# A change to a kernel

A Trainium2 kernel in raw Bass. Each change is traced through the code before it is run; then its result is given, and at the end why.

## The inputs

From the reference program:

~~~python
D_MODEL = 1024
BATCH = 1
SEQ = 256
DEPTH = 1
CHUNK = 64
EXPAND = 2
E_A = EXPAND * D_MODEL // 2
E_B = EXPAND * D_MODEL // 2
A_GROUPS = 8
A_BLOCK = 128
B_GROUPS = 8
CONV_WIDTH = 31
PLE_DIM = 256
NORM_EPS = 1e-6
LN_EPS = 1e-5
N_IN = 3 * E_A + 3 * E_B + 2 * D_MODEL
SPLIT_IDX = [E_A, 2 * E_A, 3 * E_A, 3 * E_A + E_B, 3 * E_A + 2 * E_B,
             3 * E_A + 3 * E_B, 3 * E_A + 3 * E_B + D_MODEL]
HEAD_DIM = 64
N_HEADS_A = 8
N_HEADS_B = 8
D_A = N_HEADS_A * HEAD_DIM
D_B = N_HEADS_B * HEAD_DIM
N_IDX_HEADS = 8
IDX_DIM = 64
D_RNN = 512
N_RNN_BLOCKS = 8
RNN_BLOCK = D_RNN // N_RNN_BLOCKS
CONV_WIDTH_2 = 4
LRU_C = 8.0
D_FF = 4 * D_MODEL
MOBA_BLOCK = 256
MOBA_TOPK = 3
DSA_MAX_TOPK = 256
Q_BLOCK = 128
N_BUCKETS = 32
MAX_DISTANCE = 128
N_BRANCHES = 3
N_ATTN_HEADS = N_HEADS_A + N_HEADS_B
EPS = 1e-6
NEG = -1e30
D_IN = sum(IN_SPLITS)
IN_OFFSETS = tuple(int(o) for o in np.cumsum(IN_SPLITS)[:-1])
_drawn_inputs = setup_inputs
def setup_inputs(seed=0):
    out = dict(first_inputs(seed))
    for name, value in second_inputs(seed + 1).items():
        if name != "x":
            out[name + "_2"] = value
    return out
def setup_inputs(seed=0):
    import zlib
    import numpy as np
    out = dict(_drawn_inputs(seed))
    spreads = {}
    factors = {'b_in': 3.315,
     'a_ln_g': 3.936,
     'a_ln_b': 6.404,
     'b_conv_b': 4.24,
     'b_gn_g': 3.392,
     'b_gn_b': 6.577,
     'ple_norm_g': 9.977,
     'b_r_2': 8.0,
     'b_i_2': 7.289,
     'a_bs': 2.895}
    for name, (base, spread) in spreads.items():
        noise = np.random.default_rng([zlib.crc32(name.encode()), seed]).standard_normal(out[name].shape)
        drawn = base * np.exp(spread * noise) if base else spread * noise
        out[name] = __import__('jax').numpy.asarray(drawn.astype(out[name].dtype))
    for name, factor in factors.items():
        out[name] = (out[name] * factor).astype(out[name].dtype)
    return out
~~~

## The kernel

This version passes the check below. Parts that the changes do not touch are left out, as marked.

~~~python
import numpy as np
import concourse.bass as bass
from concourse import mybir
from contextlib import ExitStack
F32 = mybir.dt.float32
F32R = mybir.dt.float32r
ALU = mybir.AluOpType
ACT = mybir.ActivationFunctionType
P = 128
S = 256
D = 1024
KD = D // P
NR = S // P
# ... lines 14 to 16 left out
DH = 64
HEADS = 8
# ... lines 19 to 28 left out
UW = 2048
SLOTS = 3
LRU_C = 8.0
C_BIN, C_NORM, C_CONVB, C_GNG, C_GNB, C_PLE, C_FIN, C_MIX = 0, 64, 72, 80, 88, 96, 104, 112
# ... lines 33 to 46 left out
FIRST = {}
for _c, (_kind, _j) in enumerate(UNITS):
    if _j == 0:
        FIRST[_kind] = _c
# ... lines 51 to 55 left out
POOL_WORDS = 1024
# ... lines 57 to 78 left out
def block_program(nc, I, onehot, causal, scratch, out):
    ctx = ExitStack()
    with ctx:
# ... lines 82 to 90 left out
        b_hi, b_lo = sb("b_hi", [P, KD, S], F32R), sb("b_lo", [P, KD, S], F32R)
        c_hi, c_lo = sb("c_hi", [P, NT, S], F32R), sb("c_lo", [P, NT, S], F32R)
        xT = sb("xT", [P, KD, S])
        abc = sb("abc", [P, 3 * UW])
        x_rows = abc[:, 0:UW].rearrange("p (r n) -> p r n", r=NR)
        v_rows = x_rows
        mix = abc[:, 0:UW].rearrange("p (t s) -> p t s", t=KD)
        gate_a = mix
        xn = abc[:, UW:2 * UW].rearrange("p (t s) -> p t s", t=KD)
        u_act = abc[:, UW:2 * UW].rearrange("p (t s) -> p t s", t=KD)
        gate_b = u_act
        conv = abc[:, 2 * UW:3 * UW].rearrange("p (t s) -> p t s", t=KD)
        sq1 = conv
        gates2 = abc[:, :].rearrange("p (t s) -> p t s", t=3 * KD)
        xcc = abc[:, 0:1024].rearrange("p (t s) -> p t s", t=NT)
        lru_r = abc[:, 1024:2048].rearrange("p (t s) -> p t s", t=NT)
        lru_i = abc[:, 2048:3072].rearrange("p (t s) -> p t s", t=NT)
        lru_a = abc[:, 3072:4096].rearrange("p (t s) -> p t s", t=NT)
# ... lines 109 to 114 stand in the diff
        qi = reg_d[:, 0:1024].rearrange("p (t s) -> p t s", t=NT)
        ki = reg_d[:, 1024:1280]
        score = reg_d[:, 1280:1664]
        keep = reg_d[:, 1664:2048]
        z = [reg_d[:, 0:384], reg_d[:, 384:768]]
        reg_e = sb("reg_e", [P, UW])
# ... lines 121 to 126 left out
        heads_sb = reg_e[0:32, 1808:1808 + P]
        qa = reg_e[:, 0:1024].rearrange("p (t s) -> p t s", t=NT)
        ka = reg_e[:, 1024:2048].rearrange("p (t s) -> p t s", t=NT)
# ... lines 130 to 137 stand in the diff
        kb = reg_f[:, 1024:2048].rearrange("p (t s) -> p t s", t=NT)
        relu_t = [reg_f[:, 0:384], reg_f[:, 384:768]]
        reg_w = sb("reg_w", [P, UW])
# ... lines 141 to 145 left out
        fin_bc = reg_w[:, 0:1024]
# ... lines 147 to 157 left out
        ones_r = ones[:, :].bitcast(F32R)
# ... lines 159 to 170 left out
        r_col = sb("r_col", [P, NR])
        wi = sb("wi", [P, NR, HEADS])
        top8 = sb("top8", [P, NR, HEADS])
        ssq = sb("ssq", [P, NR])
        rinv = sb("rinv", [P, NR])
        rstd = sb("rstd", [P, NR])
        diag = tmp[:, 1, 0:S].rearrange("p (r n) -> p r n", r=NR)
        table_probe = sb("table_probe", [1, 1])
        bn = sb("bn", [P, NR, 4, 6])
        mv = sb("mv", [P, NR, 2])
# ... lines 181 to 186 stand in the diff
        rr = sb("rr", [P, 16, NR])
        sums = ctx.enter_context(nc.psum_tensor("sums", [P, 4, 512], F32))
        U = [sums[:, i, :] for i in range(SLOTS)]
        M = [ctx.enter_context(nc.psum_tensor(f"misc{i}", [P, 512], F32)) for i in range(4)] + [sums[:, 3, :]]
        names = """loaded0 loaded1 loaded2 wiT_ready wi_T wi_ready x_loaded0 x_loaded1 vec_loaded vec2_loaded early_loaded
            late_loaded consts hi_ready lo_ready multiplied act_drained dve_drained vchain achain
# ... lines 193 to 196 left out
            ya_lo yb_hi yb_lo mg_hi mg_lo x1_hi x1_lo sq_ready ms_ready r1_std gate_sig x2_ready
            b2_hi b2_lo sq12 ms2_ready s2_std s3_pre s3_std rb_ready rcol_T rcol_ready gfree dots
            relu_done sc_step bias_rows_T rv_ready heads_ready sq_summed y_mm pool_lo_ready scratch_stored
# ... lines 200 to 207 stand in the diff
        bias_reloaded = [sems["bias_reloaded0"], sems["bias_reloaded1"]]
        Sm = sems
        block = ctx.enter_context(nc.Block())
        def unit_words(c):
            kind = UNITS[c][0]
            return {"ple": 1024, "ple2": 1024}.get(kind, UW)
        def ring_view(ring, c):
            kind = UNITS[c][0]
            if kind == "ki":
                return ring[:, c % SLOTS, :].rearrange("p (k n) -> p k n", k=KD)[:, :, 0:DH + HEADS]
            return ring[:, c % SLOTS, 0:unit_words(c)]
        off1 = {"u": 0, "v": 1024, "za": 2048, "ab": 3072, "ag": 4096, "zb": 5120, "ga": 6144, "gb": 7168}
        off2 = {"qa": 0, "ka": 512, "va": 1024, "qb": 1536, "kb": 2048, "vb": 2560, "qi": 3072, "ki": 3584,
                "wi": 3648, "xc": 3656, "yc": 4168, "g2": 4680}
# ... lines 222 to 266 left out
        def _(sy):
# ... lines 268 to 270 left out
            def load(c):
                if c >= SLOTS:
                    sy.wait_ge(Sm["lo_ready"], lo_count(c - SLOTS))
                    if shared(c - SLOTS):
                        sy.wait_ge(Sm["pool_lo_ready"], pool_count(c - SLOTS))
# ... lines 276 to 283 left out
                sy.dma_start(dst, unit_source(c)).then_inc(loaded[c % SLOTS], 16)
            for c in range(LOOP0):
# ... lines 286 to 290 left out
                if c == 1:
                    sy.dma_start(ws_rows, I["a_ws"][0].rearrange("g i j -> i g j")).then_inc(Sm["early_loaded"], 16)
                    sy.dma_start(bs_bc, I["a_bs"][0].partition_broadcast(P)).then_inc(Sm["early_loaded"], 16)
                    sy.dma_start(bias_v, I["b_in"][:, 1024:2048]).then_inc(Sm["early_loaded"], 16)
                    sy.dma_start(p_rows, I["p"][0, 0].rearrange("(r p) k -> p r k", p=P)
                                 ).then_inc(Sm["early_loaded"], 16)
                if c == FIRST["pb"] + 1:
                    sy.wait_ge(Sm["yb_ready"], 4)
                    sy.dma_start(causal_sb, causal).then_inc(Sm["late_loaded"], 16)
                    sy.dma_start(onehot_sb, onehot).then_inc(Sm["late_loaded"], 16)
                    sy.dma_start(relb_sb, I["rel_bias_2"]).then_inc(Sm["late_loaded"], 16)
                    sy.wait_ge(Sm["gfree"], 1)
# ... lines 303 to 307 left out
                if c == FIRST["wo"]:
                    sy.wait_ge(Sm["pv_mm"], 2 * HEADS)
                    sy.dma_start(fin_bc, I["final_norm_g_2"].partition_broadcast(P)).then_inc(Sm["late_loaded"], 16)
                if c == FIRST["gate"]:
                    sy.wait_ge(Sm["rv_ready"], 2)
                    sy.dma_start(scratch, rv_sb.rearrange("p (a u) -> p a u", a=1).to_broadcast([P, P // COPIES, BW])
                                 ).then_inc(Sm["scratch_stored"], 16)
                    sy.wait_ge(Sm["scratch_stored"], 16)
                if c == FIRST["gate"] + 1:
                    load_bias(sy, 0)
                    load_bias(sy, 1)
            with sy.Fori(0, LOOP_PAIRS // PAIRS_A_TURN) as i:
                for q in range(PAIRS_A_TURN):
                    for half in range(2):
                        c = LOOP0 + 2 * q + half
                        sy.wait_ge(Sm["lo_ready"], 6 * i + lo_count(c - SLOTS))
                        if half == 0:
# ... lines 325 to 329 left out
                        sy.dma_start(dst, src).then_inc(loaded[c % SLOTS], 16)
            c = LOOP0 + 2 * LOOP_PAIRS
            sy.wait_ge(Sm["lo_ready"], lo_count(c - SLOTS))
# ... lines 333 to 339 stand in the diff
        @block.gpsimd
        def _(gp):
            for t, val in ((ident, 0.0), (ones, 1.0), (o128, 1.0 / P), (o1024, 1.0 / D)):
                gp.memset(t[:, :], val).then_inc(Sm["consts"], 1)
            gp.memset(sel_var[:, :, :], 0.0).then_inc(Sm["consts"], 1)
            gp.memset(sel_bc[:, :, :], 0.0).then_inc(Sm["consts"], 1)
            gp.wait_ge(Sm["consts"], 6)
            gp.affine_select(out=ident[:, :], in_=ident[:, :], compare_op=ALU.not_equal, fill=1.0, base=0,
                             pattern=[[-1, P]], channel_multiplier=1).then_inc(Sm["consts"], 1)
            gp.affine_select(out=sel_var[:, :, :], in_=sel_var[:, :, :], compare_op=ALU.not_equal, fill=1.0 / P,
                             base=0, pattern=[[1, NT], [-1, NT]], channel_multiplier=0).then_inc(Sm["consts"], 1)
# ... lines 351 to 356 stand in the diff
                    gp.memset(w_gates, 0.0).then_inc(Sm["gfree"], 1)
                if shared(c):
                    gp.wait_ge(Sm["hi_ready"], c + 1)
                    for w0 in (0, POOL_WORDS) if pool_alone(c) else (POOL_WORDS,):
                        cols = slice(w0, w0 + POOL_WORDS)
                        gp.tensor_tensor(wlo[:, c % SLOTS, cols], raw[:, c % SLOTS, cols],
                                         whi[:, c % SLOTS, cols].bitcast(F32), ALU.subtract
                                         ).then_inc(Sm["pool_lo_ready"], 1)
                if FIRST["out"] + 2 < c <= FIRST["out"] + 5:
                    n = c - FIRST["out"] - 2
                    gp.wait_ge(Sm["sq_ready"], n + 1)
                    if n > 1:
                        gp.wait_ge(Sm["sq_summed"], n - 1)
                    gp.tensor_tensor(sq1[:, 0:2, :], sq1[:, 0:2, :], sq1[:, 2 * n:2 * n + 2, :], ALU.add
# ... lines 371 to 374 left out
                if kind == "ag":
                    gp.wait_ge(Sm["act_drained"], c - 1)
# ... lines 377 to 381 left out
                elif kind == "za":
                    gp.wait_ge(Sm["act_drained"], c - 1)
                    gp.tensor_tensor(u_act[:, 2 * j:2 * j + 2, :], u_act[:, 2 * j:2 * j + 2, :],
                                     tmp[:, (8 + j) % 3, :].rearrange("p (t s) -> p t s", t=2), ALU.mult
                                     ).then_inc(Sm["u_gated"], 1)
            for n in range(1, 4):
                gp.wait_ge(Sm["sq1_done"], n + 1)
                if n > 1:
                    gp.wait_ge(Sm["sq1_summed"], n - 1)
                gp.tensor_tensor(sq1[:, 0:2, :], sq1[:, 0:2, :], sq1[:, 2 * n:2 * n + 2, :], ALU.add
                                 ).then_inc(Sm["sq1_summed"], 1)
                gp.wait_ge(Sm["sq2_done"], n + 1)
                if n > 1:
                    gp.wait_ge(Sm["sq2_summed"], n - 1)
                gp.tensor_tensor(sq2[:, 0:2, :], sq2[:, 0:2, :], sq2[:, 2 * n:2 * n + 2, :], ALU.add
                                 ).then_inc(Sm["sq2_summed"], 1)
            gp.wait_ge(Sm["km_ready"], 2)
            for h in range(HEADS):
                wait_bias(gp, h // 2)
                if h >= 2:
                    gp.wait_ge(Sm["z_ready"], h - 1)
                bt = bias_t[:, (h // 2) % 2, h % 2, :]
                gp.tensor_tensor(bkm[h % 2][:, 0:S], bt, keep[:, 0:S], ALU.add).then_inc(Sm["bkm_ready"], 1)
                gp.tensor_tensor(bkm[h % 2][:, S:S + P], bt[:, P:S], keep[:, S:S + P], ALU.add
                                 ).then_inc(Sm["bkm_ready"], 1)
                if h % 2:
                    pair = h // 2 + 2
                    gp.wait_ge(Sm["bkm_ready"], 2 * (h + 1))
                    load_bias(gp, pair)
            for pair in range(6, 8):
                gp.wait_ge(Sm["z_ready"], 2 * (pair - 1))
                load_bias(gp, pair)
        @block.scalar
        def _(act):
            chain = [0]
            def link(ins):
                chain[0] += 1
                ins.then_inc(Sm["achain"], 1)
                act.wait_ge(Sm["achain"], chain[0])
# ... lines 421 to 427 left out
            for r in range(NR):
                act.wait_ge(Sm[f"x_loaded{r}"], 16)
                act.activation(abc[:, 2 * UW + D * r:2 * UW + D * (r + 1)], x_rows[:, r, :], ACT.Square,
                               accum_out=ssq[:, r:r + 1]).then_inc(Sm["ssq_ready"], 1)
            act.wait_ge(Sm["rinv_ready"], 1)
            act.activation(rstd[:, :], rinv[:, :], ACT.Sqrt).then_inc(Sm["rstd_ready"], 1)
            hi(0)
            for k in range(KD):
                act.wait_ge(Sm["xn_ready"], k + 1)
                act.activation(a_hi[:, k, :], xn[:, k, :], ACT.Copy).then_inc(Sm["in_hi"], 1)
            hi(1)
            def drain_tiles(c, dst, func, col):
                act.wait_ge(Sm["multiplied"], c + 1)
                for n in range(2):
                    ins = act.activation(dst(n), U[c % SLOTS][:, S * n:S * n + S], func,
                                         bias=vec[:, col + n:col + n + 1])
# ... lines 444 to 447 left out
            def take_tmp():
# ... lines 449 to 452 left out
                elif n >= 11:
                    act.wait_ge(Sm["u_gated"], n - 10)
                return n % 3
            def gn_square(b):
                act.wait_ge(Sm["d_ready"], 2 * (b + 1))
                act.activation(gn_sq, conv[:, 4 * b:4 * b + 4, :], ACT.Square).then_inc(Sm["gsq_ready"], 1)
            def gn_std(b):
                act.wait_ge(Sm["gvar_ready"], b + 1)
                act.activation(gs, M[2][0:NT, 0:S], ACT.Sqrt, bias=LN_EPS).then_inc(Sm["gstd_ready"], 1)
            def gn_silu(b):
                act.wait_ge(Sm["hn_ready"], 2 * (b + 1))
                for t in range(4 * b, 4 * b + 4):
                    act.activation(conv[:, t, :], conv[:, t, :], ACT.Silu, bias=vec[:, C_GNB + t:C_GNB + t + 1],
                                   scale=vec[:, C_GNG + t:C_GNG + t + 1]).then_inc(Sm["silu_ready"], 1)
            for c in range(1, FIRST["pa"] + 1):
# ... lines 468 to 497 left out
                if c == 2:
                    act.wait_ge(Sm["pT_ready"], 1)
                    act.activation(c_hi[:, 0:2, :], M[4][:, :].rearrange("p (k s) -> p k s", k=2), ACT.Copy
# ... lines 501 to 506 stand in the diff
                        act.wait_ge(Sm["wsT_ready"], h + 1)
                        ins = act.activation(wsT[:, 4 * h:4 * h + 4, :],
                                             M[h][:, :].rearrange("p (g i) -> p g i", g=4), ACT.Copy)
                        ins.then_inc(Sm["wsT_sb"], 1)
                if c == FIRST["u"] + 1:
                    act.wait_ge(Sm["vvar_ready"], 1)
                    act.activation(rstd[:, :], rinv[:, :], ACT.Sqrt).then_inc(Sm["vstd_ready"], 1)
                if kind == "zb":
                    act.wait_ge(Sm["y_a"], j + 1)
                    act.activation(b_hi[:, 2 * j:2 * j + 2, :], mix[:, 2 * j:2 * j + 2, :], ACT.Copy
# ... lines 517 to 536 left out
            for j in range(4):
                hi(FIRST["pb"] + 2 + j)
                act.wait_ge(Sm["mg_added"], j + 1)
# ... lines 540 to 542 left out
            act.wait_ge(Sm["lam_abs"], 1)
            act.activation(sp[:, 1, :], sp[:, 0, :], ACT.Exp, scale=-1.0).then_inc(Sm["lam_exp"], 1)
# ... lines 545 to 556 left out
            act.activation(r3_bc[:, :], M[4][:, 0:S], ACT.Sqrt, bias=EPS).then_inc(Sm["r1_std"], 1)
# ... lines 558 to 561 left out
            for j in range(4):
# ... lines 563 to 569 left out
                act.activation(sq1[:, 2 * j:2 * j + 2, :], xT[:, 2 * j:2 * j + 2, :], ACT.Square
                               ).then_inc(Sm["sq1_done"], 1)
                for k in (2 * j, 2 * j + 1):
                    ins = act.activation(sq2[:, k, :], xT[:, k, :], ACT.Square, scale=vec[:, C_FIN + k:C_FIN + k + 1])
                ins.then_inc(Sm["sq2_done"], 1)
# ... lines 575 to 583 left out
            def exps(h):
                act.wait_ge(Sm["z_ready"], h + 1)
                for r, cols in ((1, slice(0, S)), (0, slice(S, S + P))):
                    act.activation(z[h % 2][:, cols], z[h % 2][:, cols], ACT.Exp, bias=nmx[:, h, r:r + 1],
                                   accum_out=rs[:, h, r:r + 1]).then_inc(Sm["exp_done"], 1)
# ... lines 589 to 597 left out
            for c in range(FIRST["qi"] + 1, FIRST["pc2"] + 1):
# ... lines 599 to 607 left out
                if c == LRU_AT + 1:
                    for t in range(NT):
                        act.wait_ge(Sm["ri_ready"], t + 1)
                        act.activation(lru_r[:, t, :], M[t][:, 0:S], ACT.Sigmoid, bias=vec2[:, D_BR + t:D_BR + t + 1])
                        act.activation(lru_i[:, t, :], M[t][:, S:2 * S], ACT.Sigmoid,
                                       bias=vec2[:, D_BI + t:D_BI + t + 1]).then_inc(Sm["ri_act"], 1)
# ... lines 614 to 645 left out
            for j in range(6):
                if j < 4:
                    hi(FIRST["pc2"] + 3 + j)
                if j >= 4:
                    for half in range(2):
                        n = 2 * (j - 4) + half
                        act.wait_ge(Sm["mg_added"], 4 + n + 1)
                        act.activation(b_hi[:, 2 * n:2 * n + 2, :], merged[:, 2 * n:2 * n + 2, :], ACT.Copy,
                                       scale=0.5).then_inc(Sm["m2_hi"], 1)
# ... lines 655 to 677 left out
            def hi_at(slot, count_loaded, count_mult):
                act.wait_ge(loaded[slot], count_loaded)
                act.wait_ge(Sm["multiplied"], count_mult)
                act.activation(whi[:, slot, :], raw[:, slot, :], ACT.Copy).then_inc(Sm["hi_ready"], 1)
            def loop_body(i, last=False):
                for q in range(PAIRS_A_TURN):
                    for half in range(2):
                        c = LOOP0 + 2 * q + half
                        n = c + 2
                        if not (last and n > LOOP0 + 6):
                            hi_at(n % SLOTS, 32 * i + 16 * (n // SLOTS + 1), 6 * i + (n - SLOTS + 1))
                        if half == 1:
                            act.wait_ge(Sm["multiplied"], 6 * i + c)
                            act.wait_ge(Sm["h_lo"], 3 * i + q + 1)
                            act.activation(tmp[:, 0, :].rearrange("p (t s) -> p t s", t=2), sums[:, 2:4, S:2 * S],
                                           ACT.Copy).then_inc(Sm["act_drained"], 1)
                            act.wait_ge(Sm["sq_up"], 3 * i + q + 2)
                            b = 2 * ((q + 1) % 3)
                            act.activation(b_hi[:, b:b + 2, :], tmp[:, 1, :].rearrange("p (t s) -> p t s", t=2),
                                           ACT.Copy).then_inc(Sm["h_hi"], 1)
            with act.Fori(0, LOOP_PAIRS // PAIRS_A_TURN - 1) as i:
                loop_body(i)
# ... lines 700 to 710 stand in the diff
            def link(ins):
                chain[0] += 1
                ins.then_inc(Sm["vchain"], 1)
                ve.wait_ge(Sm["vchain"], chain[0])
            def col(t, n):
                return t[:, n:n + 1]
            def lo(c):
# ... lines 718 to 720 left out
                dst, src, part = ring_view(wlo, c), ring_view(raw, c), ring_view(whi, c)
                if shared(c):
                    dst, src, part = (ap[:, 0:UW - POOL_WORDS] for ap in (dst, src, part))
                ve.tensor_tensor(dst, src, part.bitcast(F32), ALU.subtract).then_inc(Sm["lo_ready"], 1)
            def split_lo(dst, src, part, done):
                ve.tensor_tensor(dst, src, part.bitcast(F32), ALU.subtract).then_inc(Sm[done], 1)
# ... lines 727 to 760 left out
            def conv_taps(n):
                for _ in range(n):
# ... lines 763 to 773 left out
                    if k == 0:
                        ve.wait_ge(Sm["h_ready"], pair + 2)
                        ve.tensor_scalar(dst, h_pad[:, t, 0:S], col(w_conv, t), col(vec, C_CONVB + t),
                                         ALU.mult, ALU.add).then_inc(Sm["tap"], 1)
                    else:
                        ve.scalar_tensor_tensor(dst, h_pad[:, t, k:k + S], col(w_conv, k * KD + t), acc,
                                                ALU.mult, ALU.add).then_inc(Sm["tap"], 1)
# ... lines 781 to 871 left out
                ve.tensor_tensor(dst, two(U[c % SLOTS][:, :]), by, ALU.mult).then_inc(Sm["dve_drained"], 1)
# ... lines 873 to 900 left out
                ve.tensor_tensor(tiles, tiles, two(tmp[:, j % 3, :]), ALU.add).then_inc(Sm["mg_added"], 1)
# ... lines 902 to 908 left out
            ve.scalar_tensor_tensor(sp[:, 0, :], lam, -1.0, lam, ALU.mult, ALU.max).then_inc(Sm["lam_abs"], 1)
# ... lines 910 to 925 left out
                ve.tensor_scalar(sp[:, 7, :], sp[:, 6, :], -LRU_C, None, ALU.mult).then_inc(Sm["lam_ready"], 1)
# ... lines 927 to 933 left out
                ve.tensor_tensor(tiles, tiles, two(U[c % SLOTS][:, :]), ALU.add).then_inc(Sm["dve_drained"], 1)
# ... lines 935 to 959 left out
            for j in range(4):
# ... lines 961 to 973 left out
                ve.tensor_tensor(tiles, tiles, two(tmp[:, j % 3, :]), ALU.add).then_inc(Sm["x2_ready"], 1)
# ... lines 975 to 978 left out
            ve.tensor_tensor(r8_bc[:, :], M[0][:, 0:S], r8_bc[:, :], ALU.add).then_inc(Sm["s3_pre"], 1)
# ... lines 980 to 985 left out
            def score_step(h):
                ve.wait_ge(Sm["relu_done"], h + 1)
                for r, cols in ((1, slice(0, S)), (0, slice(S, S + P))):
# ... lines 989 to 992 left out
                    else:
                        ve.wait_ge(Sm["sc_step"], 2 * h - (r == 1))
                        ve.scalar_tensor_tensor(score[:, cols], relu_t[h % 2][:, cols], wi[:, r, h:h + 1],
                                                score[:, cols], ALU.mult, ALU.add).then_inc(Sm["sc_step"], 1)
            topk = [0]
            def top_rounds(n):
                for _ in range(n):
# ... lines 1000 to 1002 left out
                    for r, v in views:
                        ve.wait_ge(Sm["km_step"], 4 * i - (r == 1)) if i else ve.wait_ge(Sm["sc_step"], 18)
                        ve.max(top8[:, r, :], v).then_inc(Sm["km_step"], 1)
                    for r, v in views:
                        ve.wait_ge(Sm["km_step"], 4 * i + 2 - (r == 1))
                        ve.match_replace(v, top8[:, r, :], v, TAKEN).then_inc(Sm["km_step"], 1)
            def logits(h):
# ... lines 1010 to 1020 left out
                for r, cols, b in ((1, slice(0, S), b1), (0, slice(S, S + P), b0)):
                    ve.tensor_tensor_reduce(out=z[h % 2][:, cols], in0=M[h % 2][:, cols], in1=b, scale=1.0,
                                            scalar=-3.4e38, op0=ALU.add, op1=ALU.max, accum_out=mx[:, h, r:r + 1]
                                            ).then_inc(Sm["mx_ready"], 1)
                ve.wait_ge(Sm["mx_ready"], 2 * (h + 1))
                ve.tensor_scalar(nmx[:, h, :], mx[:, h, :], -1.0, None, ALU.mult).then_inc(Sm["z_ready"], 1)
            def normalise(h):
                ve.wait_ge(Sm["exp_done"], 2 * (h + 1))
                link(ve.reciprocal(rr[:, h, :], rs[:, h, :]))
                for r, cols in ((1, slice(0, S)), (0, slice(S, S + P))):
                    ve.tensor_scalar(z[h % 2][:, cols], z[h % 2][:, cols], rr[:, h, r:r + 1], None, ALU.mult
# ... lines 1032 to 1035 left out
            for c in range(FIRST["qi"] + 1, FIRST["pc2"] + 1):
                kind, j = UNITS[c - 1]
                lo(c + 2)
                d = c - 1
# ... lines 1040 to 1059 stand in the diff
                    drain(d, two(tmp[:, j, :]), bc)
                elif kind in ("kb", "ka", "qb", "qa"):
                    dst = {"kb": kb, "ka": ka, "qb": qb, "qa": qa}[kind]
                    if kind == "qa" and j == 0:
# ... lines 1064 to 1066 left out
                elif kind in ("vb", "va"):
                    dst = vb if kind == "vb" else va
                    ve.wait_ge(Sm["multiplied"], d + 1)
                    for r in range(NR):
                        ins = ve.tensor_scalar(dst[:, r, S * j:S * j + S], U[d % SLOTS][:, S * r:S * r + S],
                                               r_col[:, r:r + 1], None, ALU.mult)
# ... lines 1073 to 1079 left out
                if kind == "qi" and j == 1:
                    ve.wait_ge(Sm["s2_std"], 1)
                    link(ve.reciprocal(r2_bc[:, :], r2_bc[:, :]))
                    for k in range(KD):
                        ve.scalar_tensor_tensor(xT[:, k, :], xT[:, k, :], col(vec, C_FIN + k), r2_bc[:, :],
                                                ALU.mult, ALU.mult).then_inc(Sm["x3_ready"], 1)
# ... lines 1086 to 1088 left out
                if c == IDX_AT + 4:
                    for r, cols in ((1, slice(0, S)), (0, slice(S, S + P))):
                        ve.wait_ge(Sm["sc_step"], 16)
                        ve.wait_ge(Sm["late_loaded"], 16 * 7)
                        ve.scalar_tensor_tensor(score[:, cols], score[:, cols], IDX_SCALE, causal_sb[:, cols],
                                                ALU.mult, ALU.add).then_inc(Sm["sc_step"], 1)
                if kind == "xc" and j == 1:
                    ve.wait_ge(Sm["xcc_ready"], 1)
                    ve.wait_ge(Sm["dve_drained"], drained_count(d))
                    for k in range(TAPS2):
                        for t in range(NT):
# ... lines 1100 to 1103 left out
                            else:
                                ve.wait_ge(Sm["xcc_ready"], NT * (k - 1) + t + 2)
                                ve.scalar_tensor_tensor(xcc[:, t, :], xc[:, t, k:k + S],
                                                        col(vec2, D_CW2 + NT * k + t), xcc[:, t, :], ALU.mult,
                                                        ALU.add).then_inc(Sm["xcc_ready"], 1)
                if TOP_AT <= c < TOP_AT + 4:
                    top_rounds(KEEP // 8 // 4)
                if c == TOP_AT + 4:
                    ve.wait_ge(Sm["km_step"], 4 * (KEEP // 8))
# ... lines 1113 to 1145 left out
            for n in range(6):
# ... lines 1147 to 1162 left out
                if kind != "pc2":
                    for half in range(2):
                        t = 4 * j + 2 * half
                        tiles = merged[:, t:t + 2, :]
                        if half == 0:
                            ve.wait_ge(Sm["vchain"], chain[0])
# ... lines 1169 to 1173 left out
                        else:
                            ins.then_inc(Sm["mg_added"], 1)
                    if kind == "pa2":
                        for half in range(2):
                            t = 4 * j + 2 * half
                            ve.wait_ge(Sm["m2_hi"], 2 * j + half + 1)
# ... lines 1180 to 1182 left out
                else:
                    ve.wait_ge(Sm["vchain"], chain[0])
                    ve.wait_ge(Sm["dve_drained"], drained_count(c))
                lo(c + 3)
            for j in range(4):
# ... lines 1188 to 1190 left out
                if j == 0:
                    ve.wait_ge(Sm["x3_ready"], KD)
                ve.tensor_tensor(tiles, tiles, two(U[c % SLOTS][:, :]), ALU.add).then_inc(Sm["dve_drained"], 1)
# ... lines 1194 to 1204 left out
            ve.reciprocal(rr[:, 0, :], rinv[:, :]).then_inc(Sm["r4_ready"], 1)
# ... lines 1206 to 1213 left out
            def relu_squares(drained, summed, count, slot):
                ve.wait_ge(Sm["act_drained"], drained)
                ve.tensor_tensor(two(tmp[:, 0, :]), sums[:, 2:4, 0:S], two(tmp[:, 0, :]), ALU.add
                                 ).then_inc(Sm["up_summed"], 1)
                ve.wait_ge(Sm["up_summed"], summed)
# ... lines 1219 to 1221 left out
            def loop_body(i, last=False):
                for q in range(PAIRS_A_TURN):
                    for half in range(2):
                        c = LOOP0 + 2 * q + half
                        if half == 1:
                            relu_squares(3 * i + (act0 + q + 1), 3 * i + (q + 1), 3 * i + (q + 2), (q + 1) % 3)
                        n = c + 2
                        if not (last and n > LOOP0 + 6):
# ... lines 1230 to 1232 left out
                                             ).then_inc(Sm["lo_ready"], 1)
            with ve.Fori(0, LOOP_PAIRS // PAIRS_A_TURN - 1) as i:
                loop_body(i)
# ... lines 1236 to 1261 stand in the diff
                return pe.transpose(dst, src[:, r, P * k:P * k + P], ident[:, :])
            def begin(c):
                pe.wait_ge(Sm["lo_ready"], lo_count(c))
# ... lines 1265 to 1295 left out
            def arriving(units, h, l, arrive, early=6, between=None):
                def tile_products(c, k):
                    hs, ls = slot3w(whi, c % SLOTS, KD), slot3w(wlo, c % SLOTS, KD)
                    for n in range(2):
                        dst, cols = U[c % SLOTS][:, S * n:S * n + S], slice(P * n, P * n + P)
# ... lines 1301 to 1319 left out
            def arrival(hi_done, lo_done, tiles_each=1, before=0):
                def arrive(k, part):
                    pe.wait_ge(Sm[lo_done if part else hi_done], before + k // tiles_each + 1)
                return arrive
            def rows_out(c, h, l, bias=None):
                begin(c)
# ... lines 1326 to 1333 stand in the diff
            def vectors_T(tile, n, at):
                pe.transpose(M[4][:, at:at + n], vec_rows[0:n, tile, :], ident[0:n, 0:n]).then_inc(Sm["vecs_T"], 1)
            for r in range(NR):
# ... lines 1337 to 1351 left out
            def conv_mean(b):
                pe.wait_ge(Sm["tap"], TAPS * NT * (b + 1))
                if b == 0:
                    pe.wait_ge(Sm["mix_ready"], KD)
# ... lines 1356 to 1375 left out
            for c in range(FIRST["pa"]):
                kind, j = UNITS[c]
                if kind == "v":
                    if j == 0:
                        pe.wait_ge(Sm["bv_lo"], 1)
# ... lines 1381 to 1498 left out
            def values(t):
                v, head = (vb, 2 * t) if t < PAIRS // 2 else (va, 2 * t - HEADS)
                cols = [slice(DH * (head + n), DH * (head + n) + DH) for n in range(2)]
# ... lines 1502 to 1507 left out
                for n, q in enumerate(halves):
                    pe.matmul(M[4][q, a + P:a + S], v[:, 1, cols[n]], pT[n][:, S:S + P], start=False, stop=True
# ... lines 1510 to 1519 left out
            for c in range(FIRST["ki"], FIRST["pc2"]):
                kind, j = UNITS[c]
                if kind in ("vb", "va"):
                    rows_out(c, b_hi, b_lo)
                elif kind == "ki":
                    begin(c)
                    product(U[c % SLOTS][0:DH + HEADS, 0:S], weights(c % SLOTS, KD, 0, DH + HEADS), tiles(b_hi, b_lo), KD
# ... lines 1527 to 1533 stand in the diff
                        ins = pe.matmul(M[3][:, r:r + 1], r_bc[0:1, P * r:P * r + P], ones[0:1, 0:1], start=True,
                                        stop=True)
# ... lines 1536 to 1544 stand in the diff
                    if c == IDX_AT + 1:
                        pe.wait_ge(Sm["wi_ready"], NR)
                    if c == IDX_AT:
                        pe.wait_ge(Sm["dve_drained"], drained_count(FIRST["ki"]))
                    dots(c - IDX_AT)
                if c == LRU_AT:
                    pe.wait_ge(Sm["relu_done"], HEADS)
# ... lines 1552 to 1599 left out
            def down_block(slot, h0, first, last):
                wh = whi[:, slot, :].rearrange("p (k n) -> p k n", k=2)
                wl = wlo[:, slot, :].rearrange("p (k n) -> p k n", k=2)
                for r in range(NR):
                    rows = slice(P * r, P * r + P)
                    for half in range(2):
                        cols = slice(512 * half, 512 * half + 512)
                        dst = M[2 * r + half][:, :]
                        for k in range(2):
                            hh, hl = b_hi[:, h0 + k, rows], b_lo[:, h0 + k, rows]
                            pe.matmul(dst, hh, wh[:, k, cols], start=first and k == 0, stop=False,
                                      skip_group_check=True)
# ... lines 1612 to 1619 stand in the diff
            def pairs(i, first=False):
                for q in range(PAIRS_A_TURN):
                    c = LOOP0 + 2 * q
                    pe.wait_ge(Sm["lo_ready"], 6 * i + lo_count(c))
                    if not (first and q == 0):
                        pe.wait_ge(Sm["up_summed"], 3 * i + q)
# ... lines 1626 to 1667 left out
~~~

## The check

Each version is built for the chip and then run in the instruction-level simulator with its race detector on. The run must end, and the outputs must be finite and agree with the reference within bounds. A version can fail by a data race, a semaphore race, a deadlock, NaN or inf, wrong values, a read of memory that it has not written, or a refusal by the build. The simulator fills memory that was never written with NaN and refuses most reads of bytes that still belong to an earlier tile. The race detector takes semaphore waits and drains, with what follows from them, as order. Queue order serves between TensorE's matmuls and transposes, except in the row-tile case below; on another engine it does not order a compute instruction's write after an earlier compute instruction's read, whatever the distance. It also counts as data races, when nothing orders them, two engines on one PSUM bank and 32-partition quadrant, reads included; two matmuls from different row tiles of one tiling mode into one bank and quadrant; and two Pool instructions in which different Q7 cores both read or both write the same 16 partitions, the cores being counted from each operand's start partition. A wait on an engine's compute instruction covers its earlier compute instructions. Most reads of SBUF or PSUM bytes last written under another tensor's name are refused, padding included.

## Change 1, to the kernel above

~~~diff
--- before.py
+++ after.py
@@ -109,6 +109,7 @@
         lru_b = abc[:, 4096:5120].rearrange("p (t s) -> p t s", t=NT)
         y_rows = abc[:, 0:UW].rearrange("p (r n) -> p r n", r=NR)
         y_sq = abc[:, UW:UW + D]
+        y_g = abc[:, 2 * UW:2 * UW + D].rearrange("p (r n) -> p r n", r=NR)
         reg_d = sb("reg_d", [P, KD * (S + PAD)])
         h_pad = reg_d[:, :].rearrange("p (t s) -> p t s", t=KD)
         sq2 = reg_d[:, 0:UW].rearrange("p (t s) -> p t s", t=KD)
@@ -130,8 +131,8 @@
         x4_rows = reg_e[:, :].rearrange("p (r n) -> p r n", r=NR)
         reg_f = sb("reg_f", [P, UW])
         bias_v = reg_f[0:1, 0:1024]
-        bias_hi = b_hi[0:1, 0:4, :].rearrange("p t s -> p (t s)")
-        bias_lo = b_lo[0:1, 0:4, :].rearrange("p t s -> p (t s)")
+        bias_rows = b_hi[:, 0:4, :].rearrange("p t s -> p (t s)")
+        bias_hi, bias_lo = bias_rows[0:1, :], bias_rows[32:33, :]
         p_rows = reg_f[:, 1024:1536].rearrange("p (r k) -> p r k", r=NR)
         merged = reg_f[:, :].rearrange("p (t s) -> p t s", t=KD)
         qb = reg_f[:, 0:1024].rearrange("p (t s) -> p t s", t=NT)
@@ -181,6 +182,7 @@
         gs, gr = r2_bc[0:NT, :], r8_bc[0:NT, :]
         wiT = r3_bc[DH:DH + HEADS, :]
         sp = sb("sp", [P, 8, NT])
+        fin_sq = sp[:, 0, :]
         mx = sb("mx", [P, 16, NR])
         nmx = sb("nmx", [P, 16, NR])
         rs = sb("rs", [P, 16, NR])
@@ -200,8 +202,8 @@
             bias_loaded0 bias_loaded1 xcc_ready ri_ready ri_act lru_act lru_dve yc_act g_act
             km_ready bkm_ready s_mm z_ready exp_done p_ready t_mm pT_copied pv_mm o_hi o_lo yc_hi
             yc_lo m2_hi m2_lo x4_hi x4_lo x4T x4_copied r4_ssq r4_ready sq_up h_hi h_lo fin_y
-            fin_ssq fin_inv fin_std fin_out stored bias_reloaded0 bias_reloaded1 mg_added km_step
-            mx_ready up_summed x3_ready u_gated bv_hi bv_lo mix_ready sq1_done sq2_done sq1_summed sq2_summed s2_ready r2_done lam_abs lam_exp lam_ready""".split()
+            fin_ssq fin_inv fin_std fin_out fin_act fin_g stored bias_reloaded0 bias_reloaded1 mg_added km_step
+            mx_ready up_summed x3_ready u_gated bv_zero bv_hi bv_lo mix_ready sq1_done sq2_done sq1_summed sq2_summed s2_ready r2_done lam_abs lam_exp lam_ready""".split()
         sems = {n: sem(n) for n in names}
         loaded = [sems["loaded0"], sems["loaded1"], sems["loaded2"]]
         bias_loaded = [sems["bias_loaded0"], sems["bias_loaded1"]]
@@ -333,7 +335,7 @@
             sy.dma_start(slot3(raw, c % SLOTS, 2), w_down[:, FF // S - 1, :, :]).then_inc(loaded[c % SLOTS], 16)
             for n in range(2 * NR):
                 r, cols = n // 2, slice(512 * (n % 2), 512 * (n % 2) + 512)
-                sy.wait_ge(Sm["fin_out"], n + 1)
+                sy.wait_ge(Sm["fin_act" if n % 2 else "fin_out"], r + 1)
                 sy.dma_start(out[0].rearrange("(r p) d -> r p d", p=P)[r][:, cols], y_rows[:, r, cols]
                              ).then_inc(Sm["stored"], 16)
             sy.wait_ge(Sm["stored"], 16 * 2 * NR)
@@ -351,6 +353,7 @@
             gp.affine_select(out=sel_bc[:, :, :], in_=sel_bc[:, :, :], compare_op=ALU.not_equal, fill=1.0, base=0,
                              pattern=[[-1, NT], [0, P]], channel_multiplier=1).then_inc(Sm["consts"], 1)
             gp.memset(h_pad[:, :, 0:PAD], 0.0).then_inc(Sm["h_ready"], 1)
+            gp.memset(bias_rows.bitcast(F32), 0.0).then_inc(Sm["bv_zero"], 1)
             for c in range(FIRST["gate"] + 1):
                 if c == FIRST["pa"] + 4:
                     gp.wait_ge(Sm["yb_ready"], 4)
@@ -501,6 +504,7 @@
                                    ).then_inc(Sm["pT_hi"], 1)
                 if c == 4:
                     act.wait_ge(Sm["early_loaded"], 64)
+                    act.wait_ge(Sm["bv_zero"], 1)
                     act.activation(bias_hi, bias_v, ACT.Copy).then_inc(Sm["bv_hi"], 1)
                 if c == 7:
                     for h in range(2):
@@ -700,11 +704,17 @@
             loop_body(LOOP_PAIRS // PAIRS_A_TURN - 1, last=True)
             act.activation(table_probe[:, :], ones[0:1, 0:1], ACT.Sqrt)
             for r in range(NR):
-                act.wait_ge(Sm["fin_y"], r + 1)
-                act.activation(y_sq, y_rows[:, r, :], ACT.Square, accum_out=ssq[:, r:r + 1]
-                               ).then_inc(Sm["fin_ssq"], 1)
+                for half in range(2):
+                    n = 2 * r + half
+                    act.wait_ge(Sm["fin_y"], n + 1)
+                    act.activation(y_sq[:, 512 * half:512 * half + 512], y_rows[:, r, 512 * half:512 * half + 512],
+                                   ACT.Square, accum_out=fin_sq[:, n:n + 1]).then_inc(Sm["fin_ssq"], 1)
                 act.wait_ge(Sm["fin_inv"], r + 1)
                 act.activation(rstd[:, r:r + 1], rinv[:, r:r + 1], ACT.Sqrt).then_inc(Sm["fin_std"], 1)
+                act.wait_ge(Sm["fin_std"], r + 1)
+                act.wait_ge(Sm["fin_g"], r + 1)
+                act.activation(y_rows[:, r, 512:1024], y_g[:, r, :], ACT.Copy, scale=rstd[:, r:r + 1]
+                               ).then_inc(Sm["fin_act"], 1)
         @block.vector
         def _(ve):
             chain = [0]
@@ -1040,20 +1050,20 @@
                 if kind == "qi":
                     drain(d, qi[:, 2 * j:2 * j + 2, :], bc)
                 elif kind == "ki":
-                    ve.wait_ge(Sm["rcol_T"], 1)
-                    ve.tensor_copy(r_col[:, :], M[3][:, 0:NR]).then_inc(Sm["rcol_ready"], 1)
-                    ve.wait_ge(Sm["rcol_ready"], 1)
                     ve.wait_ge(Sm["multiplied"], d + 1)
                     for half in range(2):
                         ve.tensor_tensor(ki[DH * half:DH * half + DH, :], U[d % SLOTS][0:DH, 0:S], r_bc[0:DH, :],
-                                         ALU.mult).then_inc(Sm["rcol_ready"], 1)
+                                         ALU.mult)
                     ve.tensor_copy(wiT, U[d % SLOTS][DH:DH + HEADS, 0:S]).then_inc(Sm["dve_drained"], 1)
                 elif kind == "xc":
                     if j == 0:
                         ve.memset(xc[:, :, 0:TAPS2 - 1], 0.0).then_inc(Sm["xcc_ready"], 1)
+                        ve.wait_ge(Sm["rcol_T"], 1)
                         ve.wait_ge(Sm["wi_T"], 1)
+                        ve.tensor_copy(r_col[:, :], M[3][:, 0:NR]).then_inc(Sm["rcol_ready"], 1)
+                        ve.wait_ge(Sm["rcol_ready"], 1)
                         for r in range(NR):
-                            ve.tensor_scalar(wi[:, r, :], M[3][:, HEADS * (r + 1):HEADS * (r + 2)], r_col[:, r:r + 1],
+                            ve.tensor_scalar(wi[:, r, :], M[2][:, HEADS * r:HEADS * (r + 1)], r_col[:, r:r + 1],
                                              None, ALU.mult).then_inc(Sm["wi_ready"], 1)
                     drain(d, xc[:, 2 * j:2 * j + 2, TAPS2 - 1:TAPS2 - 1 + S], bc)
                 elif kind == "yc":
@@ -1236,26 +1246,24 @@
             loop_body(LOOP_PAIRS // PAIRS_A_TURN - 1, last=True)
             ve.wait_ge(Sm["r4_ready"], 1)
             ve.wait_ge(Sm["x4_copied"], 4)
-            for r in range(NR):
-                ve.wait_ge(Sm["y_mm"], r + 1)
-                for half in range(2):
-                    cols = slice(512 * half, 512 * half + 512)
-                    ins = ve.scalar_tensor_tensor(y_rows[:, r, cols], M[2 * r + half][:, :], rr[:, 0, r:r + 1],
-                                                  x4_rows[:, r, cols], ALU.mult, ALU.add)
-                    if half == 0:
-                        chain[0] += 1
-                        ins.then_inc(Sm["vchain"], 1)
-                ins.then_inc(Sm["fin_y"], 1)
             ve.wait_ge(Sm["late_loaded"], 16 * 8)
             for r in range(NR):
-                ve.wait_ge(Sm["fin_ssq"], r + 1)
+                for half in range(2):
+                    n, cols = 2 * r + half, slice(512 * half, 512 * half + 512)
+                    ve.wait_ge(Sm["y_mm"], n + 1)
+                    ve.scalar_tensor_tensor(y_rows[:, r, cols], M[n][:, :], rr[:, 0, r:r + 1],
+                                            x4_rows[:, r, cols], ALU.mult, ALU.add).then_inc(Sm["fin_y"], 1)
+                ve.wait_ge(Sm["fin_y"], 2 * r + 2)
+                ve.tensor_tensor(y_g[:, r, :], y_rows[:, r, 512:1024], fin_bc[:, 512:1024], ALU.mult
+                                 ).then_inc(Sm["fin_g"], 1)
+                ve.wait_ge(Sm["fin_ssq"], 2 * r + 2)
+                link(ve.tensor_tensor(ssq[:, r:r + 1], fin_sq[:, 2 * r:2 * r + 1], fin_sq[:, 2 * r + 1:2 * r + 2],
+                                      ALU.add))
                 link(ve.tensor_scalar(rinv[:, r:r + 1], ssq[:, r:r + 1], 1.0 / D, EPS, ALU.mult, ALU.add))
                 ve.reciprocal(rinv[:, r:r + 1], rinv[:, r:r + 1]).then_inc(Sm["fin_inv"], 1)
                 ve.wait_ge(Sm["fin_std"], r + 1)
-                for half in range(2):
-                    cols = slice(512 * half, 512 * half + 512)
-                    ve.scalar_tensor_tensor(y_rows[:, r, cols], y_rows[:, r, cols], rstd[:, r:r + 1],
-                                            fin_bc[:, cols], ALU.mult, ALU.mult).then_inc(Sm["fin_out"], 1)
+                ve.scalar_tensor_tensor(y_rows[:, r, 0:512], y_rows[:, r, 0:512], rstd[:, r:r + 1],
+                                        fin_bc[:, 0:512], ALU.mult, ALU.mult).then_inc(Sm["fin_out"], 1)
         @block.tensor
         def _(pe):
             def rows_T(src, k, r, dst):
@@ -1326,8 +1334,7 @@
                 for r in range(NR):
                     dst = U[c % SLOTS][:, S * r:S * r + S]
                     if bias is not None:
-                        for n, part in enumerate((bias_hi, bias_lo)):
-                            pe.matmul(dst, ones_r[0:1, :], part[:, bias], start=n == 0, stop=False)
+                        pe.matmul(dst, ones_r, bias_rows[:, bias], start=True, stop=False)
                     ins = product(dst, row_tiles(h, l, r), weights(c % SLOTS, KD, 0, S), KD, first=bias is None)
                 ins.then_inc(Sm["multiplied"], 1)
             pe.wait_ge(Sm["consts"], 9)
@@ -1527,7 +1534,7 @@
                             ).then_inc(Sm["multiplied"], 1)
                 else:
                     columns(c, b_hi, b_lo)
-                if c == FIRST["ki"]:
+                if c == FIRST["ki"] + 1:
                     pe.wait_ge(Sm["rb_ready"], 1)
                     pe.wait_ge(Sm["x2_ready"], 4)
                     for r in range(NR):
@@ -1536,9 +1543,8 @@
                     ins.then_inc(Sm["rcol_T"], 1)
                 if c == FIRST["ki"] + 1:
                     pe.wait_ge(Sm["dve_drained"], drained_count(FIRST["ki"]))
-                    pe.wait_ge(Sm["rcol_ready"], 1)
                     for r in range(NR):
-                        ins = pe.transpose(M[3][:, HEADS * (r + 1):HEADS * (r + 2)], wiT[:, P * r:P * r + P],
+                        ins = pe.transpose(M[2][:, HEADS * r:HEADS * (r + 1)], wiT[:, P * r:P * r + P],
                                            ident[DH:DH + HEADS, DH:DH + HEADS])
                     ins.then_inc(Sm["wi_T"], 1)
                 if IDX_AT <= c < IDX_AT + 4:
@@ -1612,8 +1618,8 @@
                             pe.matmul(dst, hl, wh[:, k, cols], start=False, stop=False, skip_group_check=True)
                             ins = pe.matmul(dst, hh, wl[:, k, cols], start=False, stop=last and k == 1,
                                             skip_group_check=True)
-                    if last:
-                        ins.then_inc(Sm["y_mm"], 1)
+                        if last:
+                            ins.then_inc(Sm["y_mm"], 1)
                 if not last:
                     ins.then_inc(Sm["multiplied"], 1)
             arriving([UP0], a_hi, a_lo, arrival("x4_hi", "x4_lo"), between=residual_T)
~~~

### Trace

1. Hunks in order.
- `y_g`: view of `abc` words 4096:5120, [P, 2, 512].
- `bias_rows`: all partitions of `b_hi[:, 0:4, :]`; hi at partition 0, lo at partition 32. `b_lo` is no longer used for the bias.
- `fin_sq`: `sp[:, 0, :]`, 4 columns.
- New semaphores `fin_act`, `fin_g`, `bv_zero`.
- Sync: output stores wait on `fin_out` for even n, `fin_act` for odd n.
- Pool: memset of `bias_rows`. ScalarE: waits `bv_zero` before `bias_hi`.
- ScalarE tail: half-row squares into `fin_sq`, then a Copy scaled by `rstd` into the second half-row.
- VectorE: `r_col` copy moves from `ki` to `xc` j=0; `wi` is read from M[2]; the two `rcol_ready` increments on `ki` go.
- VectorE tail: rewritten by half-rows.
- TensorE: one K=128 bias matmul; rcol matmuls at `ki`+1; wi transposes into M[2]; `y_mm` once per half.

2. Bias bytes. The K=128 matmul `pe.matmul(dst, ones_r, bias_rows[:, bias], start=True, stop=False)` now reads 126 partitions that neither the bias copy nor the split fills. Who writes them? `gp.memset(bias_rows.bitcast(F32), 0.0)` covers partitions 0..127, words 0:1024 of `b_hi`, the same tensor name. ScalarE waits `bv_zero` 1, writes partition 0, increments `bv_hi`. The VectorE split, whose call is left out, has to read `bias_hi` and increments `bv_lo`; TensorE waits `bv_lo` 1 at v j=0. The chain memset, hi, lo, matmul is complete provided that unseen call waits `bv_hi`, which its read of `bias_hi` already needed. The sum over 128 rows of ones is hi + lo + 126 zeros: the old two-matmul value.

3. Legality of the split. Inputs `bias_v` and `bias_hi` both start at partition 0; the output starts at 32. The Trainium skill's VectorE page warns about two SBUF inputs in different quadrants; here the inputs agree and only the output moves. Partition 32 is a quadrant start. `ones` is memset as fp32 and bitcast for reading, so zeros written through an fp32 view are no new kind of operand.

4. Is `b_hi` overwritten while the bias matmuls still read it? The shown first writer is the `zb` copy after `y_a`, over the same columns on all partitions. The old `bias_hi` row lay under the same write, so the order that protected partition 0 is order against the matmul instruction, which now covers the other rows too. The memset is ordered before that write by ScalarE's own wait on `bv_zero`. Pool's neighbouring memset is of `h_pad`; both start at partition 0, so each Q7 core keeps its own 16 partitions.

5. `ki` drain without `rcol_T`. Removed: wait `rcol_T` 1, copy, wait `rcol_ready` 1. Does the drain lose an order? It reads `r_bc[0:DH]`, already needed by the `qi` drains two turns earlier through `bc`. It writes `reg_d` 1024:1280, formerly `sq2` tile 4. Pool read that tile at n=2; the s3 statistic follows, and `r8_bc` += M[0] runs on VectorE before this loop. The `qi` drain overwrote `sq2` tiles 0 and 1 before any `rcol_T`, so that protection cannot have come from the removed wait. `U[d % SLOTS]` is covered by `multiplied` d+1.

6. `rcol_ready` now ends at 1 rather than 3. Printed waits are VectorE's `wait_ge 1` and the removed TensorE one. Consumers of `ki` are the dots, which wait `dve_drained` for `ki`; that increment sits on the later VectorE copy and covers both halves. A wait for 3 in left-out lines cannot be excluded by the print, but none is shown.

7. Deadlock by hand around `ki`. TensorE at `ki`: product, `multiplied`. VectorE at `ki`: drains, `dve_drained`. TensorE at `ki`+1: `columns`, waits `rb_ready` and `x2_ready` 4, rcol matmuls, `rcol_T`; waits `dve_drained(ki)`, transposes, `wi_T`. VectorE at `xc` j=0 waits `rcol_T`, `wi_T`, copies `r_col`, waits `rcol_ready` 1, makes `wi`. No cycle: nothing at `ki` on VectorE now needs `ki`+1 on TensorE.

8. Banks. rcol matmuls have K=1 at partition 0; transposes have K=8 at partition 64: different row tiles. With the `rcol_ready` wait gone, would they meet in one bank? No: M[3] against M[2]. The PSUM page confirms that separate banks do not collide. VectorE reads M[3] and M[2] only after `wi_T`.

9. Who held M[2] before? If the s2 statistic used it, ScalarE's read ends in `s2_std`, awaited by VectorE at `qi` j=1, before the `ki` drain whose count TensorE awaits. Who takes it next? The dots' bank choice is left out. At `IDX_AT + 1` TensorE waits `wi_ready` NR, after both reads of M[2] and M[3]. That placement fits a first dots step in M[0] and M[1] and a second in M[2] and M[3]; the print does not settle it.

10. `r_col` readers: the `vb`/`va` drains use it. They need `xc` j=0 to come earlier in UNITS; the list is left out. `wi_ready` being needed at the second dots step points to an early `xc`.

11. `y_mm`. In `down_block` the increment sits inside `for half`, after the k loop: values 1, 2, 3, 4 for banks M[0..3]. VectorE waits n+1 and reads `M[n]`. While it reads M[0], TensorE writes M[1]: another bank. MATMULs complete in order, so the count is sound.

12. Tail, r=0. VectorE: `fin_y` 1, 2; waits 2; `y_g[:, 0]` → `fin_g` 1; waits `fin_ssq` 2. ScalarE: waits `fin_y` 1, squares half 0 into `fin_sq` column 0; waits 2, column 1; `fin_ssq` 2; waits `fin_inv` 1. VectorE: linked add into `ssq`, linked scale, reciprocal, `fin_inv` 1; waits `fin_std` 1. ScalarE: Sqrt, `fin_std` 1, waits 1 and `fin_g` 1, Copy, `fin_act` 1. r=1: `fin_y` 3, 4, `fin_ssq` 4, `fin_inv` 2, `fin_g` 2, `fin_act` 2. All thresholds are met.

13. Write-after-read in the tail. ScalarE's Copy overwrites `y_rows[:, r, 512:1024]`, read by its own Square and by the `y_g` product. The Square is ordered by `fin_ssq` → `fin_inv`; the product by `fin_g`. VectorE's in-place write of 0:512 follows the half-0 Square by `fin_ssq`. `y_sq` rewritten at r=1 lies behind `fin_inv` 1. The `fin_sq` columns are distinct, and `accum_out` fills each before its read. `rinv` is rewritten after `r4_ready`.

14. `y_g` lies over `gates2` tiles 16 to 19 and `lru_b`. `mg_added` → `m2_hi` → a VectorE wait orders the old reads before the new write. `sp` column 0 was retired in the LRU constants, far behind many cross-engine waits.

15. The `vchain` count: the two unwaited increments go together with their `chain[0] += 1`; the two `link` calls per row keep count and semaphore in step.

16. The scaled Copy: `scale=rstd[:, r:r + 1]`. The ScalarE page allows a [128,1] pointer for scale, and bias is left at its default. Result = y·g·rstd, the old product in another order. Stores: n=1 waits `fin_act` 1, n=2 `fin_out` 2, n=3 `fin_act` 2, each matching its writer.

17. No fault stands in the printed lines. The riskiest new access is the wi transpose into M[2], closed behind by `pe.wait_ge(Sm["dve_drained"], drained_count(FIRST["ki"]))` and ahead by `pe.wait_ge(Sm["wi_ready"], NR)`, with the dots' bank order the residual doubt; a bank race there would be the likeliest failure. The forecast is a pass.

Verdict before the run: it passes the check (chance of passing: 83 in 100).

### Result

The version passed the check.

## Why change 1 passed

A near version failed with a data race:

~~~text
PsumBankConflict: PSUM bank conflict (core 0): PE WRITE(misc3) and the earlier DVE READ(misc3) both use PSUM bank 7, partitions 0-31, and nothing orders them: the earlier instruction is DVE instruction #461 and engine PE is only synchronized with DVE instructions through #458.
Prior Instruction I-2364 : DVE TensorCopy wait:S[rcol_T]>=1 out=[dt.float32@s_r_col_set:[[2, 128], [1, 2]]] in=[dt.float32@misc3_set:[[512, 128], [1, 2]]]  update:S[rcol_ready]++1
[cut]
~~~

From that version to this one:

~~~diff
--- before.py
+++ after.py
@@ -1060,9 +1060,9 @@
                         ve.memset(xc[:, :, 0:TAPS2 - 1], 0.0).then_inc(Sm["xcc_ready"], 1)
                         ve.wait_ge(Sm["rcol_T"], 1)
+                        ve.wait_ge(Sm["wi_T"], 1)
                         ve.tensor_copy(r_col[:, :], M[3][:, 0:NR]).then_inc(Sm["rcol_ready"], 1)
                         ve.wait_ge(Sm["rcol_ready"], 1)
-                        ve.wait_ge(Sm["wi_T"], 1)
                         for r in range(NR):
-                            ve.tensor_scalar(wi[:, r, :], M[3][:, HEADS * (r + 1):HEADS * (r + 2)], r_col[:, r:r + 1],
+                            ve.tensor_scalar(wi[:, r, :], M[2][:, HEADS * r:HEADS * (r + 1)], r_col[:, r:r + 1],
                                              None, ALU.mult).then_inc(Sm["wi_ready"], 1)
                     drain(d, xc[:, 2 * j:2 * j + 2, TAPS2 - 1:TAPS2 - 1 + S], bc)
@@ -1545,5 +1545,5 @@
                     pe.wait_ge(Sm["dve_drained"], drained_count(FIRST["ki"]))
                     for r in range(NR):
-                        ins = pe.transpose(M[3][:, HEADS * (r + 1):HEADS * (r + 2)], wiT[:, P * r:P * r + P],
+                        ins = pe.transpose(M[2][:, HEADS * r:HEADS * (r + 1)], wiT[:, P * r:P * r + P],
                                            ident[DH:DH + HEADS, DH:DH + HEADS])
                     ins.then_inc(Sm["wi_T"], 1)
~~~

The riskiest spot is the pair of TensorE writes at `ki`+1, once `pe.wait_ge(Sm["rcol_ready"], 1)` is gone. In the earlier kernel that wait, like the `dve_drained` wait before it, held the `wiT` transposes back until VectorE had copied `r_col` out of M[3], so sharing M[3] was safe.

The near version dropped it, kept the transposes in M[3], and copied `r_col` after `rcol_T` alone, at `xc` j=0 and so behind the `dve_drained` increment of `ki`. TensorE could then write misc3 during the copy. The message names that pair: DVE TensorCopy I-2364, `wait:S[rcol_T]>=1`, is #461, and PE is ordered with DVE only through #458. The deciding rule is the message's and the PSUM page's: two engines on one bank and quadrant need an order, though columns differ.

Here the transposes go to `M[2][:, HEADS * r:HEADS * (r + 1)]`, and `ve.wait_ge(Sm["wi_T"], 1)` stands before the copy. For the named pair either change alone would give separation or order (each alone: not run). The bank move also keeps the K=1 matmuls at partition 0 and the K=8 transposes at partition 64, different row tiles, out of one bank. That the wait alone would leave that second conflict is likely, not run.

From `IDX_AT + 1` on, `pe.wait_ge(Sm["wi_ready"], NR)` holds TensorE behind both reads; the banks of `dots`, whose first step at `IDX_AT` does not have that wait, are not printed.

On a chip. No chip run of this version is shown, and a pass in the simulator leaves that open.

The trace in hindsight. The forecast was right. Step 8 decided it: it asked what the lost `rcol_ready` wait had kept apart, and closed it with M[3] against M[2] and VectorE reading both only after `wi_T`. The run settles for the checker the doubts of step 9 on the owners of M[2], step 6 on an unseen wait for 3, and step 10 on unit order. Steps 2, 6, 9, 10 and 14 rested on left-out lines: the split call, other `rcol_ready` waits, the banks of `dots`, UNITS, and the last readers of `gates2` and `lru_b`.

To carry over. When a change removes a wait that kept a TensorE write behind another engine's PSUM read, check that the write now has a different bank or quadrant, or that the two are still ordered, and check the row tiles of the TensorE writes that share a bank.
